# Gated layer with normalised projections, linear attention, convolution, merge and output norm

A Trainium2 kernel in raw Bass, and a series of changes to it. Each change is traced through the code, then its result is given.

The kernel streams weight chunks by DMA into a ring of four `RAW` slots; ScalarE copies each into the high half of a `WS` slot, VectorE writes the remainder into the low half, and TensorE multiplies them with the high and low parts of `U`. Eight gate trips and eight convolution trips of 32 chunks each are followed by eight merge trips and the output projection. The merge trips use a seven-product scheme for `N_SEVEN` = 6 block pairs, whose operand sums `seven_sums`, `seven_hi` and `seven_lo` place in `XT`, `SV` and part of `U` near the end of the last convolution trip. Most SBUF tensors are placed by hand, and those from `region_m` and `region_t` share bytes between phases. Engines are ordered only by counting semaphores such as `hi_ready`, `lo_ready`, `w_used`, `v_sums` and `consts`.

## The inputs

The reference program's inputs, by name, type and shape:

~~~text
x: float32 [1, 256, 4096]
norm_w: float32 [1, 4096]
w_in: float32 [1, 4096, 24576]
lb_logits: float32 [2, 2048]
hgrn_norm_w: float32 [1, 128]
conv_w: float32 [1, 3, 2048]
w_branch_a: float32 [1, 2048, 4096]
w_branch_b: float32 [1, 2048, 4096]
gate_bias: float32 [1, 2, 4096]
w_out: float32 [1, 4096, 4096]
final_norm_w: float32 [4096]
~~~

## The kernel

This version passes the check below. Parts that the changes do not touch are left out, as marked.

~~~python
import concourse.bass as bass
from concourse import mybir
from contextlib import ExitStack
F32 = mybir.dt.float32
F32R = mybir.dt.float32r
U32 = mybir.dt.uint32
ALU = mybir.AluOpType
ACT = mybir.ActivationFunctionType
AX = mybir.AxisListType
P = 128
T = 256
D = 4096
KT = D // P
BW = 2048
KB = BW // P
GW = 256
OW = 512
KC = 2
RING = 4
CD, CB = KT // KC, KB // KC
NP = BW // GW
NM = D // OW
XW = 512
XP = D // XW
XC = 1024
EARLY = (CD - RING) // 2
SLOTS = CD
PERIOD = 256
LEVELS = (1, 2, 4, 8, 16, 32, 64, 128)
EPS = 1e-6
BLOCK_QF, BLOCK_VG, BLOCK_CH, BLOCK_BG = slice(0, 2), slice(2, 4), slice(5, 7), slice(4, 8, 3)
G_A, G_B = 8 * BW, 8 * BW + D
X_WITH = {0: 0, 1: 1, 2: 2, 4: 3, 6: 4, 8: 5, 10: 6, 12: 7}
FQ_AT, CONV_AT, MERGED_AT = 24, 2, 3
BRANCH = 2 * CD
MERGE = 2 * CD + 2 * CB
CONV_CHUNK = NP * BRANCH
MERGE_CHUNK = 2 * CONV_CHUNK
OUT_CHUNK = MERGE_CHUNK + NM * MERGE
CONV_GROUP = 2 * NP
MERGE_GROUP = 2 * CONV_GROUP
OUT_GROUP = MERGE_GROUP + 4 * NM
KH = KT // 2
N_SEVEN = 6
M_BYTES = 32 * 1024
UNITS = []
for kind in "NNSNNSNSNNSNSNSN":
    n_so_far = sum(1 for other, _ in UNITS if other == kind)
    UNITS.append((kind, n_so_far if kind == "S" else N_SEVEN + n_so_far))
BLOCKS = [7 if kind == "S" else 4 for kind, _ in UNITS]
FIRST = [sum(BLOCKS[:u]) for u in range(len(UNITS))]
N_BLOCKS = sum(BLOCKS)
QRING = 11
LAST_S = max(u for u, (kind, _) in enumerate(UNITS) if kind == "S")
AHEAD_UNITS = 2
NORM_BATCHES = ((0, 8), (8, 16), (16, 24), (24, 28), (28, 32))
def build(nc, x, norm_w, w_in, lb_logits, hgrn_norm_w, conv_w, w_branch_a, w_branch_b,
          gate_bias, w_out, final_norm_w, out):
    ctx = ExitStack()
    with ctx:
        def sb(name, shape, dt=F32):
            return ctx.enter_context(nc.sbuf_tensor(name, shape, dt))
        def at(name, shape, offset, dt=F32):
            return nc.alloc_sbuf_tensor_at(name, shape, dt, offset=offset)
        def sem(name):
            return ctx.enter_context(nc.semaphore(name))
        base = (nc.sbuf_base + PERIOD - 1) // PERIOD * PERIOD
        region_u = base
        region_y = region_u + KT * 2 * T * 4
        region_r = region_y + 2 * KB * 2 * T * 4
        region_w = region_r + RING * KC * OW * 4
        region_m = region_w + RING * KC * 2 * OW * 4
        region_g = region_m + M_BYTES
        region_t = region_g + 2 * 2 * OW * 4
        region_end = region_t + 2 * (T + 2) * 4
        ctx.enter_context(nc.sbuf_tensor("arena", [P, (region_end - nc.sbuf_base + 3) // 4], F32))
        U = at("U", [P, KT, 2 * T], region_u, F32R)
        Y = at("Y", [P, 2 * KB, 2 * T], region_y, F32R)
        XS = at("XS", [P, 2, D], region_y)
        H = at("H", [P, 2, D], region_y)
        XR = at("XR", [P, 2, D], region_y + 2 * D * 4)
        QS = at("QS", [P, QRING, 2 * OW], region_w, F32R)
        QF = at("QF", [P, QRING, 2 * OW], region_w)
        RP = [at(f"RP{i}", [P, 4, OW], region_r + 2 * i * KC * OW * 4) for i in range(2)]
        WS = [QS[:, KC * i:KC * i + KC, :] for i in range(RING)]
        RAW = [RP[i // 2][:, i % 2 * KC:(i % 2 + 1) * KC, :] for i in range(RING)]
        region_v = region_m + (QRING - 2 * RING) * 2 * OW * 4
        XT = at("XT", [P, 3, N_SEVEN, P], region_m)
        SV = at("SV", [P, 3, N_SEVEN, 2 * P], region_v, F32R)
        SF32 = at("SF32", [P, 3, N_SEVEN, 2 * P], region_v)
        MB = [at(f"MB{i}", [P, 2, OW], region_v + i * 2 * OW * 4) for i in range(4)]
        NT = [at(f"NT{i}", [P, 8, T], region_y + i * 8 * T * 4) for i in range(2)]
        FW = at("FW", [P, D], region_m)
        SQA = at("SQA", [P, XW], region_m)
        SQD = at("SQD", [P, XW], region_m + 4 * XW)
        VEC1 = at("VEC1", [P, P], region_m + 8 * XW)
        VEC2 = at("VEC2", [P, P], region_m + 8 * XW + 4 * P)
        VEC0 = at("VEC0", [KT, P], region_m + 8 * XW + 8 * P)
        ONES = at("ONES", [P, P], region_m + 8 * XW + 12 * P)
        W2 = 2 * T
        VG = at("VG", [P, 2, 2 * T], region_m + 4 * W2)
        SF, SG, PRE, K, SUF = [at(n, [P, W2], region_m + 4 * W2 * (i + 3))
                               for i, n in enumerate(("SF", "SG", "PRE", "K", "SUF"))]
        QX = at("QX", [P, 4, 192], region_m + 32 * W2)
        scr = region_m + 32 * W2 + 16 * 192
        KL = at("KL", [P, 2, W2], scr)
        QR = at("QR", [P, 2, T], scr + 16 * T)
        AD = at("AD", [P, 4, P], scr + 24 * T)
        AO = at("AO", [P, 2, P], scr + 32 * T)
        O = at("O", [P, W2], scr + 36 * T)
        O2 = at("O2", [P, W2], scr + 44 * T)
        GA, GB = [at(n, [P, 2, OW], region_g + i * 2 * OW * 4) for i, n in enumerate(("GA", "GB"))]
        DG = at("DG", [P, T], region_g + 2 * OW * 4)
        CF, CSG, CSF, CK = [at(n, [P, 2, T], region_g + 4 * W2 * i) for i, n in enumerate(("CF", "CSG", "CSF", "CK"))]
        UP = at("UP", [P, 2, T + 2], region_t)
        TMP = at("TMP", [P, OW], region_t)
        RB = at("RB", [P, T], region_t)
        MASK = sb("MASK", [P, 6 * 64])
        IDN = sb("IDN", [P, P])
        NW = sb("NW", [P, KT])
        VT1 = sb("VT1", [P, 32])
        VT2 = sb("VT2", [P, 49])
        LB = sb("LB", [P, 16])
        OMLB = sb("OMLB", [P, 16])
        LT = sb("LT", [P, 48])
        SSQ = sb("SSQ", [P, 2, NM])
        ST = sb("ST", [P, 20])
        RS = sb("RS", [P, 5, 4])
        EPT = sb("EPT", [P, 1])
        HW0 = VT2[:, 48:49]
        PS = [ctx.enter_context(nc.psum_tensor(f"PS{i}", [P, 2, OW], F32)) for i in range(2)]
        QL = ctx.enter_context(nc.psum_tensor("QL", [P, 4, 512], F32))
        SC = [QL[:, 0, :], QL[:, 1, :]]
        OB, SS = QL[:, 2, :], QL[:, 3, :]
        M_DRAM = nc.dram_tensor("merged_rows", (NM, P, 2, OW), F32, kind="Internal").ap()
        XB = [b[:, 0:T] for b in (PS[1][:, 0, :], PS[1][:, 1, :], SC[0], SC[1], OB, SS)]
        EPS_WRITTEN, IDN_WRITTEN, N_CONSTS = 1, 3, 19
        raw_loaded = [sem(f"raw_loaded{i}") for i in range(RING)]
        hi_ready = sem("hi_ready")
        lo_ready = sem("lo_ready")
        w_used = sem("w_used")
        drained = sem("drained")
        x_loaded = [sem(f"x_loaded{i}") for i in range(XP)]
# ... lines 144 to 146 left out
        vec_loaded = sem("vec_loaded")
        consts = sem("consts")
        x_sq = sem("x_sq")
        x_var = sem("x_var")
# ... lines 151 to 163 left out
        v_sums = sem("v_sums")
        v_hi = sem("v_hi")
        v_ready = sem("v_ready")
        t_sum = sem("t_sum")
# ... lines 168 to 201 left out
        OUT_PIECES = [(0, 0, out_dve, 1), (0, 1, out_act, 1), (0, 2, out_dve, 2), (0, 3, out_act, 2),
                      (1, 0, out_dve, 3), (1, 1, out_act, 3), (1, 2, out_dve, 4), (1, 3, out_act, 4)]
        def inv_rms(b):
            return ST[:, 12 + b:13 + b]
        def pair(t):
            return t[:, :].rearrange("p (t n) -> p t n", t=2)
        def runs(first, count):
            first %= QRING
            head = min(count, QRING - first)
            return [(first, head, 0)] + ([(0, count - head, head)] if count > head else [])
        block = ctx.enter_context(nc.Block())
        @block.sync
        def _(sp):
            sp.dma_start(VEC0[:, :], norm_w.rearrange("a (k p) -> (a k) p", p=P)).then_inc(gain_loaded, 16)
            def load_x(j):
                cols = slice(j * XW, (j + 1) * XW)
                sp.dma_start(XS[:, :, cols], x[0, :, cols].rearrange("(b p) c -> p b c", p=P)).then_inc(x_loaded[j], 16)
            def rows(c):
                return slice(c * KC * P, (c + 1) * KC * P)
# ... lines 221 to 229 left out
            def load_wide(w, col, c, chunk):
                s = c % RING
                sp.wait_ge(lo_ready, chunk - (RING - 1))
                src = w[rows(c), bass.ds(col, OW)]
                sp.dma_start(RAW[s][:, :, :], src.rearrange("(k p) c -> p k c", p=P)).then_inc(raw_loaded[s], 16 * KC)
            def load_vectors():
                sp.dma_start(VEC1[0:32, :], lb_logits.rearrange("a (k p) -> (a k) p", p=P)).then_inc(vec_loaded, 16)
                sp.dma_start(VEC2[0:48, :], conv_w.rearrange("a b (k p) -> (a b k) p", p=P)).then_inc(vec_loaded, 16)
                sp.dma_start(VEC2[48:49, :], hgrn_norm_w).then_inc(vec_loaded, 16)
            def branch(i, kinds, chunk0, first=False):
                for n, blocks in enumerate(kinds):
                    for c in range(CD):
                        if first and n == 0:
                            if c in X_WITH:
                                load_x(X_WITH[c])
                            if c == CD - 1:
                                load_vectors()
                        load_pair(blocks, i, c, chunk0 + BRANCH * i + n * CD + c,
                                  free=not (first and n == 0 and c < RING))
# ... lines 249 to 253 left out
            def load_gates(i, k, c, chunk):
                s = c % RING
                src = w_in[0][k * P:(k + 1) * P, G_A:G_A + 2 * D].rearrange("p (g c) -> p g c", c=D)
                sp.wait_ge(lo_ready, chunk - (RING - 1))
                sp.dma_start(RAW[s][:, :, :], src[:, :, bass.ds((i + 1) * OW - OW, OW)]).then_inc(raw_loaded[s], 16 * KC)
            def merge(i, first=False, last=False):
                chunk = MERGE_CHUNK + MERGE * i
# ... lines 261 to 274 left out
                for n, w in enumerate((w_branch_a, w_branch_b)):
                    for c in range(CB):
                        load_wide(w[0], (i + 1) * OW - OW, c, chunk + 2 * CD + n * CB + c)
                        at_c = n * CB + c
                        if last and at_c >= 4 and at_c % 2 == 0:
                            for m in ((0, 1, 2, 3) if at_c == 4 else (at_c // 2 + 1,) if at_c < 12 else ()):
                                if m == 0:
                                    sp.wait_ge(w_used, chunk + 2 * CD)
                                if m >= 4:
                                    sp.wait_ge(m_turned, m - 3)
# ... lines 285 to 289 left out
            with sp.Fori(0, NM // 2) as i:
                for n in range(2):
# ... lines 292 to 294 left out
                    if n == 0:
                        sp.wait_ge(w_used, OUT_CHUNK)
                        sp.wait_ge(m_ready, NM)
                    cols = bass.ds(col, OW)
# ... lines 299 to 306 left out
        def _(pool):
            pool.memset(EPT[:, :], EPS).then_inc(consts, 1)
            pool.memset(IDN[:, :], 0.0).then_inc(consts, 1)
            pool.wait_ge(consts, 2)
            pool.affine_select(out=IDN[:, :], in_=IDN[:, :], compare_op=ALU.not_equal, fill=1.0, base=0,
                               pattern=[[-1, P]], channel_multiplier=1).then_inc(consts, 1)
            pool.memset(MASK[:, :], 1.0).then_inc(consts, 1)
            pool.memset(AD[:, :, :], 0.0).then_inc(consts, 1)
            pool.memset(KL[:, :, :], 0.0).then_inc(consts, 1)
            pool.memset(ONES[:, :], 1.0).then_inc(consts, 1)
            pool.wait_ge(consts, 7)
            for n, m in enumerate(LEVELS[:6]):
                v = MASK[:, n * 64:(n + 1) * 64].rearrange("p (j r) -> p j r", r=m)
                pool.affine_select(out=v, in_=v, compare_op=ALU.is_ge, fill=0.0, base=0,
                                   pattern=[[-2 * m, 64 // m], [0, m]], channel_multiplier=1).then_inc(consts, 1)
                pool.wait_ge(consts, 8 + 2 * n)
                pool.affine_select(out=v, in_=v, compare_op=ALU.is_ge, fill=0.0, base=m - 1,
                                   pattern=[[2 * m, 64 // m], [0, m]], channel_multiplier=-1).then_inc(consts, 1)
        @block.scalar
        def _(act):
            act.wait_ge(consts, EPS_WRITTEN)
            act.activation(ST[:, 19:20], EPT[:, :], ACT.Sqrt)
            def hi(chunk, s, free=True):
                act.wait_ge(raw_loaded[s], (chunk - s) * (16 * KC // RING) + 16 * KC)
                if free:
                    act.wait_ge(w_used, chunk - (RING - 1))
                act.activation(WS[s][:, :, 0:OW], RAW[s][:, :, :], ACT.Copy).then_inc(hi_ready, 1)
            act.wait_ge(gain_out, 1)
            for c in range(CD):
                for k in range(KC * c, KC * (c + 1)):
                    act.wait_ge(x_turned, k + 1)
                    act.activation(U[:, k, 0:T], XB[k % len(XB)], ACT.Copy, scale=NW[:, k:k + 1]).then_inc(u_hi, 1)
                hi(c, c % RING, free=c >= RING)
                if c % 2 == 1:
# ... lines 341 to 345 left out
            def attention(a, slot):
                if slot == 1:
                    act.wait_ge(drained, 2 * a + 2)
                    act.activation(pair(SG), VG[:, :, T:2 * T], ACT.Sigmoid).then_inc(gate_g, 1)
                if slot == 11:
                    act.wait_ge(o_done, a + 1)
                    for g in range(4):
                        act.activation(O2[:, g * P:(g + 1) * P], OB[:, g * P:(g + 1) * P], ACT.Square,
                                       accum_out=RS[:, 4, g:g + 1])
                    act.drain()
                    act.activation(RS[:, 0, :], RS[:, 4, :], ACT.Sqrt, bias=EPT[:, :],
                                   scale=1.0 / P).then_inc(std_ready, 1)
            def gates(i):
                for h in range(2):
                    one = bass.ds(i * 2 + h, 1)
                    act.activation(PRE[:, h * T:(h + 1) * T], SF[:, h * T:(h + 1) * T], ACT.Identity,
                                   scale=OMLB[:, one], bias=LB[:, one])
                act.drain()
                act.activation(K[:, :], PRE[:, :], ACT.Copy, scale=-1.0, bias=1.0).then_inc(gate_f, 1)
            def norm_hi(n):
                act.wait_ge(u_scaled, n + 1)
                a, b = NORM_BATCHES[n]
                act.activation(U[:, a:b, 0:T], NT[n % 2][:, 0:b - a, :], ACT.Copy).then_inc(u_norm_hi, 1)
            def seven_hi():
                act.wait_ge(v_sums, 1)
                act.activation(SV[:, :, :, 0:P], SF32[:, :, :, P:2 * P], ACT.Copy)
                act.activation(U[:, 0:N_SEVEN, P:T], XT[:, 2, :, :], ACT.Copy).then_inc(v_hi, 1)
            def branch(i, chunk0, a=None, first=False, is_conv=False, last=False):
                for slot in range(SLOTS):
                    for c in (2 * slot, 2 * slot + 1):
                        if not (first and slot < EARLY):
                            hi(chunk0 + BRANCH * i + c + RING, c % RING)
                    if first and slot in (11, 13, 15):
                        norm_hi((slot - 11) // 2)
                    if last and slot == 11:
                        seven_hi()
                    if a is not None:
                        attention(a, slot)
                    if first and slot == 3:
                        act.wait_ge(x_var, 1)
                        act.activation(ST[:, 10:12], ST[:, 8:10], ACT.Sqrt, bias=EPT[:, :], scale=1.0 / D).then_inc(x_std, 1)
                    if first and slot == 10:
                        act.wait_ge(lb_shift, 1)
                        act.activation(LT[:, 0:32], LT[:, 0:32], ACT.Exp).then_inc(lb_exp, 1)
                    if not is_conv and slot == 13:
                        act.wait_ge(fq_turned, i + 1)
                        act.activation(SF[:, :], SC[0][:, :], ACT.Sigmoid)
                    if not is_conv and slot == 14:
                        act.drain()
                        if a is None:
                            act.wait_ge(lb_ready, 1)
                        else:
                            act.wait_ge(level_ready, 8 * a + 8)
                        gates(i)
                    if is_conv and slot == 7:
                        act.wait_ge(w_used, chunk0 + BRANCH * i + CD)
                        act.wait_ge(drained, CONV_GROUP + 2 * i)
                        act.activation(CSF[:, :, :], PS[0][:, :, T:2 * T], ACT.Sigmoid).then_inc(gate_c, 1)
                    if is_conv and slot == 15:
                        act.wait_ge(w_used, chunk0 + BRANCH * i + 2 * CD)
                        act.wait_ge(drained, CONV_GROUP + 2 * i + 1)
                        act.activation(CSF[:, :, :], PS[1][:, :, 0:T], ACT.Copy).then_inc(gate_c, 1)
                if first:
                    norm_hi(3)
                    norm_hi(4)
# ... lines 411 to 417 left out
            def block_free(i, n):
                if n >= QRING:
                    act.wait_ge(block_used, (N_BLOCKS - 1) * i + (n - QRING + 1))
            def seven(i, u, n_th):
                chunk, n = MERGE_CHUNK + MERGE * i + 2 * u, FIRST[u]
                s = 2 * u % RING
                for t in (s, s + 1):
                    act.wait_ge(raw_loaded[t], (chunk - s) * (16 * KC // RING) + 16 * KC)
                block_free(i, n + 2)
                for q, count, done in runs(n, 3):
                    op = act.activation(QS[:, q:q + count, 0:OW], RP[s // 2][:, 1 + done:1 + done + count, :], ACT.Copy)
                op.then_inc(hi_ready, 2)
                for m in range(2):
                    act.wait_ge(t_sum, 2 * N_SEVEN * i + (2 * n_th + m + 1))
                    for q, count, _ in runs(n + 3 + 2 * m, 2):
                        op = act.activation(QS[:, q:q + count, 0:OW], QF[:, q:q + count, OW:2 * OW], ACT.Copy)
                    op.then_inc(t_hi, 1)
            def plain(i, u, h):
                c = 2 * u + h
                chunk, n, s = MERGE_CHUNK + MERGE * i + c, FIRST[u] + 2 * h, c % RING
                act.wait_ge(raw_loaded[s], (chunk - s) * (16 * KC // RING) + 16 * KC)
                block_free(i, n + 1)
                for q, count, done in runs(n, 2):
                    op = act.activation(QS[:, q:q + count, 0:OW], RAW[s][:, done:done + count, :], ACT.Copy)
                op.then_inc(hi_ready, 1)
            def after_gates(i, c):
                slots = (2 * c, 2 * c + 1)
                n = max(m for m in range(N_BLOCKS) if m % QRING in slots)
                if n < N_BLOCKS - 1:
                    act.wait_ge(block_used, (N_BLOCKS - 1) * i + (n + 1))
                    hi(MERGE_CHUNK + MERGE * i + 2 * CD + c, c, free=False)
                else:
                    hi(MERGE_CHUNK + MERGE * i + 2 * CD + c, c)
            def merge(i, first=False, last=False):
                chunk = MERGE_CHUNK + MERGE * i
                group = MERGE_GROUP + 4 * i
                act.wait_ge(v_ready, 1)
                n_th = 0
                for u, (kind, _) in enumerate(UNITS):
# ... lines 457 to 475 left out
            def turned_hi(n):
                act.wait_ge(m_turned, n + 1)
                for j in range(2):
                    op = act.activation(U[:, 4 * n + 2 * j:4 * n + 2 * j + 2, 0:T], pair(SC[j]), ACT.Copy)
                op.then_inc(m_hi, 1)
# ... lines 481 to 501 left out
            for b in range(2):
# ... lines 503 to 506 left out
                for half, c, done, _ in OUT_PIECES:
                    if half == b and done is out_act:
                        piece = H[:, b, c * XC:(c + 1) * XC]
                        act.activation(piece, piece, ACT.Copy, scale=inv_rms(b)).then_inc(out_act, 1)
        @block.vector
        def _(dve):
            def after():
                dve.drain()
# ... lines 515 to 527 left out
            def lo(chunk, s):
                dve.wait_ge(hi_ready, chunk + 1)
                dve.tensor_tensor(WS[s][:, :, OW:2 * OW], RAW[s][:, :, :], WS[s][:, :, 0:OW],
                                  ALU.subtract).then_inc(lo_ready, 1)
            for c in range(CD):
                for k in range(KC * c, KC * (c + 1)):
                    dve.wait_ge(u_hi, k + 1)
                    dve.scalar_tensor_tensor(U[:, k, T:2 * T], XB[k % len(XB)], NW[:, k:k + 1], U[:, k, 0:T],
                                             ALU.mult, ALU.subtract).then_inc(u_ready, 1)
                lo(c, c % RING)
                if c % 2 == 1:
# ... lines 539 to 551 left out
                rstd(ST[:, 12:14], ST[:, 10:12], ST[:, 14:16], ST[:, 16:18])
                after()
                for b in range(2):
                    op = dve.tensor_scalar(DG[:, b * P:(b + 1) * P], IDN[:, :], inv_rms(b), None, ALU.mult)
                op.then_inc(rms_ready, 1)
            def norm_scale(n):
                a, b = NORM_BATCHES[n]
                t = NT[n % 2][:, 0:b - a, :]
                dve.wait_ge(w_used, CD + (b + 1) // KC)
                after()
                dve.tensor_tensor(t, U[:, a:b, 0:T], U[:, a:b, T:2 * T], ALU.add)
                after()
                dve.tensor_tensor(t, t, RB[:, :].unsqueeze(1).broadcast_to([P, b - a, T]), ALU.mult).then_inc(u_scaled, 1)
            def norm_lo(n):
                a, b = NORM_BATCHES[n]
                dve.wait_ge(u_norm_hi, n + 1)
                dve.tensor_tensor(U[:, a:b, T:2 * T], NT[n % 2][:, 0:b - a, :], U[:, a:b, 0:T], ALU.subtract).then_inc(u_norm, 1)
            def seven_sums():
                def whole(dst, k, b):
                    cols = slice(b * P, (b + 1) * P)
                    dve.tensor_tensor(dst, U[:, k:k + N_SEVEN, cols], U[:, k:k + N_SEVEN, T + b * P:T + (b + 1) * P], ALU.add)
                x11, x21, x22 = [XT[:, n, :, :] for n in range(3)]
                s2, s3, s4 = [SF32[:, n, :, P:2 * P] for n in range(3)]
                x12 = s4
                whole(x11, 0, 0)
                whole(x12, KH, 0)
                whole(x21, 0, 1)
                whole(x22, KH, 1)
                after()
                dve.tensor_tensor(x22, x21, x22, ALU.subtract)
                dve.tensor_tensor(s3, x11, x21, ALU.subtract)
                after()
                dve.tensor_tensor(s2, x22, x11, ALU.subtract)
                after()
                dve.wait_ge(w_used, MERGE_CHUNK - CD + (N_SEVEN + 1) // KC)
                dve.tensor_tensor(s4, x12, s2, ALU.add).then_inc(v_sums, 1)
            def seven_lo():
                dve.wait_ge(v_hi, 1)
                dve.tensor_tensor(SV[:, :, :, P:2 * P], SF32[:, :, :, P:2 * P], SV[:, :, :, 0:P], ALU.subtract)
                dve.tensor_tensor(U[:, 0:N_SEVEN, T + P:2 * T], XT[:, 2, :, :], U[:, 0:N_SEVEN, P:T], ALU.subtract).then_inc(v_ready, 1)
                after()
            def lower_bounds():
                dve.wait_ge(vec_turned, 1)
                dve.tensor_copy(VT1[:, :], SC[1][:, 0:32])
                dve.tensor_copy(VT2[:, :], SC[1][:, 32:81])
                after()
                dve.tensor_tensor(LT[:, 32:48], VT1[:, 0:16], VT1[:, 16:32], ALU.max)
                after()
                dve.tensor_tensor(LT[:, 0:16], VT1[:, 0:16], LT[:, 32:48], ALU.subtract)
                dve.tensor_tensor(LT[:, 16:32], VT1[:, 16:32], LT[:, 32:48], ALU.subtract).then_inc(lb_shift, 1)
                dve.wait_ge(consts, N_CONSTS)
                dve.wait_ge(lb_exp, 1)
                dve.tensor_tensor(LT[:, 32:48], LT[:, 0:16], LT[:, 16:32], ALU.add)
                after()
                dve.reciprocal(LT[:, 32:48], LT[:, 32:48])
                after()
                dve.tensor_tensor(LB[:, :], LT[:, 0:16], LT[:, 32:48], ALU.mult)
                after()
                dve.tensor_scalar(OMLB[:, :], LB[:, :], -1.0, 1.0, ALU.mult, ALU.add).then_inc(lb_ready, 1)
            def halves(t, m):
                v = t.rearrange("p (n two m) -> p n two m", two=2, m=m)
                return v[:, :, 0, :], v[:, :, 1, :]
# ... lines 614 to 668 left out
            def attention(a, slot):
# ... lines 670 to 691 left out
                if slot == 14:
# ... lines 693 to 697 left out
                    after()
                    dve.tensor_tensor(ys[:, :, T:2 * T], pair(O), ys[:, :, 0:T], ALU.subtract).then_inc(y_ready, 1)
            def convolve(a, step, factor, u, held=False):
                if step == 0:
# ... lines 702 to 718 left out
                if step == 2:
# ... lines 720 to 723 left out
                    after()
                    dve.tensor_tensor(ys[:, :, T:2 * T], CK[:, :, :], ys[:, :, 0:T], ALU.subtract).then_inc(y_ready, 1)
                    after()
            def scaled(dst, src):
                for b in range(2):
                    op = dve.tensor_scalar(dst[:, b, :], src[:, b, :], inv_rms(b), None, ALU.mult)
                return op
            def take(dst, src, first):
                return scaled(dst, src) if first else dve.tensor_copy(dst[:, :, :], src[:, :, :])
            def branch(i, chunk0, a=None, first=False, is_conv=False, conv_of=None, last=False):
                for slot in range(SLOTS):
                    for c in (2 * slot, 2 * slot + 1):
                        if a is not None and c == 2 * slot + 1 and 2 <= slot < 10:
                            dve.wait_ge(level_done, 8 * a + slot - 1)
                        if not (first and slot < EARLY):
                            lo(chunk0 + BRANCH * i + c + RING, c % RING)
                    if first and slot == 3:
                        x_rms()
                    if first and slot == 9:
                        dve.wait_ge(rms_spread, 1)
                        dve.tensor_copy(RB[:, :], SC[0][:, 0:T])
                    if first and slot == 10:
                        lower_bounds()
                    if first and slot in (10, 12, 14):
                        norm_scale((slot - 10) // 2)
                    if first and slot in (11, 13, 15):
                        norm_lo((slot - 11) // 2)
                    if last and slot == 10:
                        seven_sums()
                    if last and slot == 12:
                        seven_lo()
                    if a is not None:
                        attention(a, slot)
                    if conv_of is not None and 2 <= slot < 5:
                        convolve(conv_of, slot - 2, SC[1], SC[0])
                    if slot == 7:
                        after()
                        dve.wait_ge(w_used, chunk0 + BRANCH * i + CD)
                        if is_conv:
                            dve.wait_ge(gate_c, 2 * i + 1)
                            dve.tensor_tensor(CF[:, :, :], PS[0][:, :, T:2 * T], CSF[:, :, :], ALU.mult)
                            after()
                            dve.tensor_tensor(CF[:, :, :], PS[0][:, :, 0:T], CF[:, :, :], ALU.mult).then_inc(drained, 1)
                        else:
                            take(GA, PS[0], first).then_inc(drained, 1)
                        after()
                    if slot == 14 and not is_conv:
                        dve.wait_ge(fq_turned, i + 1)
                        dve.tensor_copy(QX[:, :, 0:P], SC[1][:, :].rearrange("p (g x) -> p g x", g=4))
                    if slot == 15:
                        after()
                        dve.wait_ge(w_used, chunk0 + BRANCH * i + 2 * CD)
                        if is_conv:
                            dve.wait_ge(gate_c, 2 * i + 2)
                            dve.tensor_tensor(CSG[:, :, :], PS[1][:, :, T:2 * T], CSF[:, :, :], ALU.mult).then_inc(drained, 1)
                        else:
                            take(VG, PS[1], first).then_inc(drained, 1)
                        after()
                if first:
                    norm_scale(3)
                    norm_lo(3)
                    norm_scale(4)
                    norm_lo(4)
# ... lines 787 to 793 left out
            def seven(i, u, n_th):
# ... lines 795 to 798 left out
                for t in (s, s + 1):
                    dve.wait_ge(raw_loaded[t], (chunk - s) * (16 * KC // RING) + 16 * KC)
                if n + 6 >= QRING:
                    dve.wait_ge(block_used, (N_BLOCKS - 1) * i + (n + 6 - QRING + 1))
# ... lines 803 to 815 left out
                for m in range(2):
                    dve.wait_ge(t_hi, 2 * N_SEVEN * i + (2 * n_th + m + 1))
                    for q, count, _ in runs(n + 3 + 2 * m, 2):
                        op = dve.tensor_tensor(QS[:, q:q + count, OW:2 * OW], QF[:, q:q + count, OW:2 * OW],
                                               QS[:, q:q + count, 0:OW], ALU.subtract)
                    op.then_inc(t_ready, 1)
            def plain(i, u, h):
                c = 2 * u + h
                chunk, n, s = MERGE_CHUNK + MERGE * i + c, FIRST[u] + 2 * h, c % RING
                dve.wait_ge(hi_ready, chunk + 1)
                for q, count, done in runs(n, 2):
                    op = dve.tensor_tensor(QS[:, q:q + count, OW:2 * OW], RAW[s][:, done:done + count, :],
                                           QS[:, q:q + count, 0:OW], ALU.subtract)
                op.then_inc(lo_ready, 1)
# ... lines 830 to 846 left out
            def gates_late(i):
                dve.wait_ge(w_used, MERGE_CHUNK + MERGE * i + 2 * CD)
                dve.tensor_tensor(GA[:, :, :], QL[:, 0:2, :], GA[:, :, :], ALU.add)
                dve.tensor_tensor(GB[:, :, :], QL[:, 2:4, :], GB[:, :, :], ALU.add).then_inc(drained, 1)
            def turned_lo(n):
                dve.wait_ge(m_hi, n + 1)
                for j in range(2):
                    k = slice(4 * n + 2 * j, 4 * n + 2 * j + 2)
                    op = dve.tensor_tensor(U[:, k, T:2 * T], pair(SC[j]), U[:, k, 0:T], ALU.subtract)
                op.then_inc(m_ready, 1)
            def merge(i, first=False, last=False):
# ... lines 858 to 870 left out
                for c in range(2 * CB + RING):
# ... lines 872 to 878 left out
                    if c == CB - 1 + RING:
                        dve.wait_ge(w_used, chunk + 2 * CD + CB)
                        dve.wait_ge(merge_gate, 2 * i + 1)
                        dve.tensor_tensor(GA[:, :, :], PS[0][:, :, :], GA[:, :, :], ALU.mult).then_inc(drained, 1)
                dve.wait_ge(w_used, chunk + MERGE)
                dve.wait_ge(merge_gate, 2 * i + 2)
                dve.tensor_tensor(GB[:, :, :], PS[1][:, :, :], GB[:, :, :], ALU.mult).then_inc(drained, 1)
# ... lines 886 to 892 left out
            def output(i, first=False, last=False):
                for n in range(2):
# ... lines 895 to 900 left out
                    cols = bass.ds((i * 2 + n + 1) * OW - OW, OW)
                    dve.wait_ge(w_used, OUT_CHUNK + 2 * CD * i + CD * (n + 1))
                    dve.wait_ge(xr_loaded[n], i * 32 + 32)
                    if not (first and n == 0):
# ... lines 905 to 938 left out
        def _(pe):
            pe.wait_ge(consts, IDN_WRITTEN)
            pe.wait_ge(gain_loaded, 16)
            pe.transpose(PS[0][:, 0, 0:KT], VEC0[:, :], IDN[0:KT, 0:KT]).then_inc(gain_turned, 1)
            def turn_x(k):
                if k % (XW // P) == 0:
                    pe.wait_ge(x_loaded[k // (XW // P)], 16)
                if k >= len(XB):
                    pe.wait_ge(u_ready, k - len(XB) + 1)
                for b in range(2):
                    op = pe.transpose(XB[k % len(XB)][:, b * P:(b + 1) * P], XS[:, b, k * P:(k + 1) * P], IDN[:, :])
                op.then_inc(x_turned, 1)
# ... lines 951 to 963 left out
            def turn(bank, blocks, done):
                for g, block in enumerate(blocks):
                    op = pe.transpose(bank[:, g * P:(g + 1) * P], block, IDN[:, :])
                op.then_inc(done, 1)
# ... lines 968 to 999 left out
            def turn_fq(i, first):
                pe.wait_ge(drained, 2 * i + 1)
                if first:
                    pe.wait_ge(lb_ready, 1)
                blocks = [GA[:, b, h * P:(h + 1) * P] for h in range(4) for b in range(2)]
                for g in range(4):
                    pe.transpose(SC[1][:, g * P:(g + 1) * P], blocks[g], IDN[:, :])
                turn(SC[0], blocks[4:], fq_turned)
            def turn_conv(a, factor, u):
                pe.wait_ge(drained, CONV_GROUP + 2 * a + 2)
                blocks = [(h, b) for h in range(2) for b in range(2)]
                for g, (h, b) in enumerate(blocks):
                    pe.transpose(factor[:, g * P:(g + 1) * P], CF[:, b, h * P:(h + 1) * P], IDN[:, :])
                turn(u, [CSG[:, b, h * P:(h + 1) * P] for h, b in blocks], conv_turned)
            def turn_merged(i, rows):
                blocks = [rows[:, b, t * P:(t + 1) * P] for t in range(4) for b in range(2)]
                for g in range(4):
                    pe.transpose(SC[0][:, g * P:(g + 1) * P], blocks[g], IDN[:, :])
                turn(SC[1], blocks[4:], m_turned)
            def turn_vectors():
                pe.wait_ge(vec_loaded, 48)
                pe.transpose(SC[1][:, 0:32], VEC1[0:32, :], IDN[0:32, 0:32])
                pe.transpose(SC[1][:, 32:81], VEC2[0:49, :], IDN[0:49, 0:49]).then_inc(vec_turned, 1)
            def group(chunk0, n0, n_chunks, left, k_start, par, gidx, between, free=True, x_first=False, normed=False):
                if free:
                    pe.wait_ge(drained, gidx - 1)
                for c in range(n_chunks):
                    if x_first:
                        for k in range(KC * (c + 1), min(KC * (c + 2), KT)):
                            turn_x(k)
                        pe.wait_ge(u_ready, KC * (c + 1))
                    at_chunk = n0 + c
                    if normed:
                        for n, (a, _) in enumerate(NORM_BATCHES):
                            if a == KC * c:
                                pe.wait_ge(u_norm, n + 1)
                    pe.wait_ge(lo_ready, chunk0 + at_chunk + 1)
                    product(par, at_chunk % RING, left[:, k_start:k_start + n_chunks * KC, :], c * KC,
                            n_chunks * KC).then_inc(w_used, 1)
                    between(at_chunk)
            def branch(i, chunk0, group0, a=None, first=False, is_conv=False, conv_of=None):
                def between(c):
                    if a is not None:
                        attention(a, c)
                    if first and c == CD + 1:
                        turn_vectors()
                    if first and c == CD + 1:
                        pe.wait_ge(consts, 7)
                        pe.wait_ge(rms_ready, 1)
                        pe.matmul(SC[0][:, 0:T], ONES[:, :], DG[:, :], start=True, stop=True).then_inc(rms_spread, 1)
                    if not is_conv and c == FQ_AT:
                        turn_fq(i, first)
                    if conv_of is not None and c == CONV_AT:
                        turn_conv(conv_of, SC[1], SC[0])
                for n in range(2):
                    group(chunk0 + BRANCH * i, n * CD, CD, U, 0, n, group0 + 2 * i + n, between,
                          free=not first, x_first=first and n == 0,
                          normed=chunk0 == 0 and n == 0 and not first)
            branch(0, 0, 0, first=True)
            with pe.Fori(1, NP) as i:
                branch(i, 0, 0, a=i - 1)
            branch(0, CONV_CHUNK, CONV_GROUP, a=NP - 1, is_conv=True)
            with pe.Fori(1, NP) as i:
                branch(i, CONV_CHUNK, CONV_GROUP, is_conv=True, conv_of=i - 1)
            def three(bank, top, low, q, start, stop):
                w = QS[:, q % QRING, :]
                pe.matmul(bank, top, w[:, 0:OW], start=start, stop=False)
                pe.matmul(bank, top, w[:, OW:2 * OW], start=False, stop=False)
                return pe.matmul(bank, low, w[:, 0:OW], start=False, stop=stop)
            def halves_of(k, b):
                return U[:, k, b * P:(b + 1) * P], U[:, k, T + b * P:T + (b + 1) * P]
            def summed(n, j):
                return SV[:, n, j, 0:P], SV[:, n, j, P:2 * P]
            def plain(i, u, j):
                chunk, n = MERGE_CHUNK + MERGE * i + 2 * u, FIRST[u]
                final = u == len(UNITS) - 1
                for h in range(2):
                    pe.wait_ge(lo_ready, chunk + h + 1)
                    for g in range(2):
# ... lines 1079 to 1081 left out
                        if final and h == 1 and g == 1:
                            op.then_inc(w_used, 2 * CD)
                        else:
                            op.then_inc(block_used, 1)
            def seven(i, u, j, n_th):
                chunk, n = MERGE_CHUNK + MERGE * i + 2 * u, FIRST[u]
                start, stop = n_th == 0, n_th == N_SEVEN - 1
                pe.wait_ge(lo_ready, chunk + 2)
                three(PS[0][:, 0, :], *halves_of(j, 0), n, start, stop).then_inc(block_used, 1)
                three(QL[:, 0, :], *summed(2, j), n + 1, False, False).then_inc(block_used, 1)
                three(QL[:, 2, :], *halves_of(KH + j, 0), n + 2, False, False).then_inc(block_used, 1)
                pe.wait_ge(t_ready, 2 * N_SEVEN * i + (2 * n_th + 1))
                three(PS[1][:, 1, :], *halves_of(j, 1), n + 3, start, stop).then_inc(block_used, 1)
                three(PS[1][:, 0, :], *summed(1, j), n + 4, start, stop).then_inc(block_used, 1)
                pe.wait_ge(t_ready, 2 * N_SEVEN * i + (2 * n_th + 2))
                three(PS[0][:, 1, :], *summed(0, j), n + 5, start, stop).then_inc(block_used, 1)
                three(QL[:, 3, :], *halves_of(KH + j, 1), n + 6, False, False).then_inc(block_used, 1)
            def gates(i, first):
                pe.wait_ge(v_ready, 1)
                pe.wait_ge(y_ready, 2 * NP - 1)
                pe.wait_ge(drained, MERGE_GROUP + 4 * i - 2)
# ... lines 1103 to 1135 left out
            def output(i, first=False, last=False):
                for n in range(1 if last else 2):
                    pe.wait_ge(drained, OUT_GROUP + 2 * i + n - 1)
                    for c in range(CD):
# ... lines 1140 to 1142 left out
                        pe.wait_ge(lo_ready, at_chunk + 1)
                        product(n, c % RING, U, c * KC, KT).then_inc(w_used, 1)
                        if first and n == 0 and c == MERGED_AT:
                            pe.wait_ge(merged, NM)
# ... lines 1147 to 1154 left out
            for c in range(CD - RING):
                pe.wait_ge(lo_ready, chunk0 + c + 1)
                product(1, c % RING, U, c * KC, KT).then_inc(w_used, 1)
            for b in range(2):
                for c in range(CD - RING, CD):
# ... lines 1160 to 1163 left out
_INS = ["x", "norm_w", "w_in", "lb_logits", "hgrn_norm_w", "conv_w", "w_branch_a", "w_branch_b",
        "gate_bias", "w_out", "final_norm_w"]
def kernel(**inputs):
# ... lines 1167 to 1172 left out
    for name in _INS:
        a = np.ascontiguousarray(inputs[name])
        arrays[f"in_{name}"] = a
        args.append(nc.dram_tensor(f"in_{name}", a.shape, mb.dt.from_np(a.dtype), kind="ExternalInput").ap())
    out = nc.dram_tensor("out_dram", (1, T, D), F32, kind="ExternalOutput").ap()
# ... lines 1178 to 1181 left out
~~~

## The check

Each version is built for the chip and then run in the instruction-level simulator with its race detector on. The run must end, and the outputs must be finite and agree with the reference within bounds. A version can fail by a data race (a PSUM bank conflict among them), a semaphore race, a deadlock, NaN or inf, wrong values, a read of memory that it has not written, or a refusal by the build. The simulator fills memory that was never written with NaN and refuses most reads of bytes that still belong to an earlier tile.

## Change 1, to the kernel above

This one passes the check and is taken as given; a later change starts from it.

~~~diff
--- before.py
+++ after.py
@@ -85,7 +85,7 @@
         WS = [QS[:, KC * i:KC * i + KC, :] for i in range(RING)]
         RAW = [RP[i // 2][:, i % 2 * KC:(i % 2 + 1) * KC, :] for i in range(RING)]
         region_v = region_m + (QRING - 2 * RING) * 2 * OW * 4
-        XT = at("XT", [P, 3, N_SEVEN, P], region_m)
+        XT = at("XT", [P, 4, N_SEVEN, P], region_m)
         SV = at("SV", [P, 3, N_SEVEN, 2 * P], region_v, F32R)
         SF32 = at("SF32", [P, 3, N_SEVEN, 2 * P], region_v)
         MB = [at(f"MB{i}", [P, 2, OW], region_v + i * 2 * OW * 4) for i in range(4)]
@@ -114,7 +114,7 @@
         CF, CSG, CSF, CK = [at(n, [P, 2, T], region_g + 4 * W2 * i) for i, n in enumerate(("CF", "CSG", "CSF", "CK"))]
         UP = at("UP", [P, 2, T + 2], region_t)
         TMP = at("TMP", [P, OW], region_t)
-        RB = at("RB", [P, T], region_t)
+        RB = sb("RB", [P, T])
         MASK = sb("MASK", [P, 6 * 64])
         IDN = sb("IDN", [P, P])
         NW = sb("NW", [P, KT])
@@ -369,7 +369,7 @@
             def seven_hi():
                 act.wait_ge(v_sums, 1)
                 act.activation(SV[:, :, :, 0:P], SF32[:, :, :, P:2 * P], ACT.Copy)
-                act.activation(U[:, 0:N_SEVEN, P:T], XT[:, 2, :, :], ACT.Copy).then_inc(v_hi, 1)
+                act.activation(U[:, 0:N_SEVEN, P:T], XT[:, 3, :, :], ACT.Copy).then_inc(v_hi, 1)
             def branch(i, chunk0, a=None, first=False, is_conv=False, last=False):
                 for slot in range(SLOTS):
                     for c in (2 * slot, 2 * slot + 1):
@@ -570,9 +570,8 @@
                 def whole(dst, k, b):
                     cols = slice(b * P, (b + 1) * P)
                     dve.tensor_tensor(dst, U[:, k:k + N_SEVEN, cols], U[:, k:k + N_SEVEN, T + b * P:T + (b + 1) * P], ALU.add)
-                x11, x21, x22 = [XT[:, n, :, :] for n in range(3)]
+                x11, x12, x21, x22 = [XT[:, n, :, :] for n in range(4)]
                 s2, s3, s4 = [SF32[:, n, :, P:2 * P] for n in range(3)]
-                x12 = s4
                 whole(x11, 0, 0)
                 whole(x12, KH, 0)
                 whole(x21, 0, 1)
@@ -583,12 +582,12 @@
                 after()
                 dve.tensor_tensor(s2, x22, x11, ALU.subtract)
                 after()
-                dve.wait_ge(w_used, MERGE_CHUNK - CD + (N_SEVEN + 1) // KC)
+                dve.wait_ge(w_used, MERGE_CHUNK - CD + N_SEVEN // KC)
                 dve.tensor_tensor(s4, x12, s2, ALU.add).then_inc(v_sums, 1)
             def seven_lo():
                 dve.wait_ge(v_hi, 1)
                 dve.tensor_tensor(SV[:, :, :, P:2 * P], SF32[:, :, :, P:2 * P], SV[:, :, :, 0:P], ALU.subtract)
-                dve.tensor_tensor(U[:, 0:N_SEVEN, T + P:2 * T], XT[:, 2, :, :], U[:, 0:N_SEVEN, P:T], ALU.subtract).then_inc(v_ready, 1)
+                dve.tensor_tensor(U[:, 0:N_SEVEN, T + P:2 * T], XT[:, 3, :, :], U[:, 0:N_SEVEN, P:T], ALU.subtract).then_inc(v_ready, 1)
                 after()
             def lower_bounds():
                 dve.wait_ge(vec_turned, 1)
~~~

## Change 2, on top of change 1

This one passes the check and is taken as given; later changes start from it.

~~~diff
--- before.py
+++ after.py
@@ -42,7 +42,6 @@
 OUT_GROUP = MERGE_GROUP + 4 * NM
 KH = KT // 2
 N_SEVEN = 6
-M_BYTES = 32 * 1024
 UNITS = []
 for kind in "NNSNNSNSNNSNSNSN":
     n_so_far = sum(1 for other, _ in UNITS if other == kind)
@@ -70,7 +69,7 @@
         region_r = region_y + 2 * KB * 2 * T * 4
         region_w = region_r + RING * KC * OW * 4
         region_m = region_w + RING * KC * 2 * OW * 4
-        region_g = region_m + M_BYTES
+        region_g = region_m + 32 * 1024
         region_t = region_g + 2 * 2 * OW * 4
         region_end = region_t + 2 * (T + 2) * 4
         ctx.enter_context(nc.sbuf_tensor("arena", [P, (region_end - nc.sbuf_base + 3) // 4], F32))
@@ -582,7 +581,7 @@
                 after()
                 dve.tensor_tensor(s2, x22, x11, ALU.subtract)
                 after()
-                dve.wait_ge(w_used, MERGE_CHUNK - CD + N_SEVEN // KC)
+                dve.wait_ge(w_used, MERGE_CHUNK - CD + (N_SEVEN + 1) // KC)
                 dve.tensor_tensor(s4, x12, s2, ALU.add).then_inc(v_sums, 1)
             def seven_lo():
                 dve.wait_ge(v_hi, 1)
~~~

## Change 3, on top of change 2

~~~diff
--- before.py
+++ after.py
@@ -113,7 +113,7 @@
         CF, CSG, CSF, CK = [at(n, [P, 2, T], region_g + 4 * W2 * i) for i, n in enumerate(("CF", "CSG", "CSF", "CK"))]
         UP = at("UP", [P, 2, T + 2], region_t)
         TMP = at("TMP", [P, OW], region_t)
-        RB = sb("RB", [P, T])
+        RB = at("RB", [P, T], region_t)
         MASK = sb("MASK", [P, 6 * 64])
         IDN = sb("IDN", [P, P])
         NW = sb("NW", [P, KT])
@@ -581,7 +581,7 @@
                 after()
                 dve.tensor_tensor(s2, x22, x11, ALU.subtract)
                 after()
-                dve.wait_ge(w_used, MERGE_CHUNK - CD + (N_SEVEN + 1) // KC)
+                dve.wait_ge(w_used, MERGE_CHUNK - CD + N_SEVEN // KC)
                 dve.tensor_tensor(s4, x12, s2, ALU.add).then_inc(v_sums, 1)
             def seven_lo():
                 dve.wait_ge(v_hi, 1)
~~~

The change places `RB` at `region_t` instead of allocating it with `sb`, and writes the `w_used` term in `seven_sums` as `N_SEVEN // KC`. Two things are to be checked: whether every read of `RB` in `norm_scale` is ordered before `UP` or `TMP` writes those bytes, and whether the `w_used` count covers every product reading the `U` blocks that `seven_hi` overwrites.

`RB` takes 1024 bytes at `region_t`, shared with `UP` and `TMP`. VectorE fills all of it at slot 9 of the `first` branch and reads it in `norm_scale` at slots 10, 12 and 14 and twice after the slots. From slot 9 on, that branch runs `lo`, `lower_bounds`, `norm_scale`, `norm_lo`, `take` and the copy into `QX`, whose destinations all lie outside `region_t`. `a` and `conv_of` are unset, and `x_rms` came at slot 3.

The fifth multiply with `RB` raises `u_scaled` to 5. `norm_hi(4)` on ScalarE waits for that 5, and `norm_lo(4)` on VectorE waits for `u_norm_hi` 5. Both queues are strict FIFO, as the Trainium skill ("PSUM — Partial Sum Buffer") states, so what either engine writes in later trips follows the last read of `RB`.

`N_SEVEN // KC` is 6 // 2 = 3, equal to 7 // 2. The wait for 512 - 16 + 3 = 499 spans chunks 0 to 498, and chunks 496, 497 and 498 are the last to read `U` blocks 0 to 5 before they are overwritten.

Verdict: it passes the check.

Result: the version passed the check.

## Change 4, on top of change 2

~~~diff
--- before.py
+++ after.py
@@ -368,7 +368,7 @@
             def seven_hi():
                 act.wait_ge(v_sums, 1)
                 act.activation(SV[:, :, :, 0:P], SF32[:, :, :, P:2 * P], ACT.Copy)
-                act.activation(U[:, 0:N_SEVEN, P:T], XT[:, 3, :, :], ACT.Copy).then_inc(v_hi, 1)
+                act.activation(U[:, 0:N_SEVEN, P:T], XT[:, 2, :, :], ACT.Copy).then_inc(v_hi, 1)
             def branch(i, chunk0, a=None, first=False, is_conv=False, last=False):
                 for slot in range(SLOTS):
                     for c in (2 * slot, 2 * slot + 1):
@@ -581,7 +581,7 @@
                 after()
                 dve.tensor_tensor(s2, x22, x11, ALU.subtract)
                 after()
-                dve.wait_ge(w_used, MERGE_CHUNK - CD + (N_SEVEN + 1) // KC)
+                dve.wait_ge(w_used, MERGE_CHUNK - CD + N_SEVEN // KC)
                 dve.tensor_tensor(s4, x12, s2, ALU.add).then_inc(v_sums, 1)
             def seven_lo():
                 dve.wait_ge(v_hi, 1)
~~~

The change makes `seven_hi` copy plane 2 of `XT` into `U` instead of plane 3, and writes the `w_used` term in `seven_sums` as `N_SEVEN // KC`. Two things are to be checked: whether `seven_hi` rounds into `U` the same `XT` values that `seven_lo` subtracts from, and whether the `w_used` count covers every product reading the `U` blocks that `seven_hi` overwrites.

Plane 2 of `XT` is `x21` and plane 3 is `x22`, which `dve.tensor_tensor(x22, x21, x22, ALU.subtract)` makes final. Both are written before `v_sums` rises, and `seven_sums` does not rewrite plane 2. `seven_hi` now stores the rounded `x21` in `U[:, 0:N_SEVEN, P:T]`. `seven_lo`, after `v_hi`, computes plane 3 minus `U[:, 0:N_SEVEN, P:T]`, that is, minus what `U` really holds.

The sources differ, yet high plus low is still the final `x22`, because the low part absorbs the difference. `three` adds high times both weight halves and low times the high weight half. The product it omits, low times low, now pairs a full-sized low part with a weight's rounding remainder. Together with the rounding of that low part into `F32R`, this costs precision and replaces no operand.

The term `N_SEVEN // KC` is 3, as 7 // 2 was, so the wait asks for 496 + 3 = 499. Blocks 0 to 5 of `U` are read two per chunk by chunks 496, 497 and 498, and 499 increments include all three.

Verdict: it passes the check.

Result: the version passed the check.

## Change 5, on top of change 2

~~~diff
--- before.py
+++ after.py
@@ -581,12 +581,12 @@
                 after()
                 dve.tensor_tensor(s2, x22, x11, ALU.subtract)
                 after()
-                dve.wait_ge(w_used, MERGE_CHUNK - CD + (N_SEVEN + 1) // KC)
+                dve.wait_ge(w_used, MERGE_CHUNK - CD + N_SEVEN // KC)
                 dve.tensor_tensor(s4, x12, s2, ALU.add).then_inc(v_sums, 1)
             def seven_lo():
                 dve.wait_ge(v_hi, 1)
                 dve.tensor_tensor(SV[:, :, :, P:2 * P], SF32[:, :, :, P:2 * P], SV[:, :, :, 0:P], ALU.subtract)
-                dve.tensor_tensor(U[:, 0:N_SEVEN, T + P:2 * T], XT[:, 3, :, :], U[:, 0:N_SEVEN, P:T], ALU.subtract).then_inc(v_ready, 1)
+                dve.tensor_tensor(U[:, 0:N_SEVEN, T + P:2 * T], XT[:, 2, :, :], U[:, 0:N_SEVEN, P:T], ALU.subtract).then_inc(v_ready, 1)
                 after()
             def lower_bounds():
                 dve.wait_ge(vec_turned, 1)
~~~

The change makes `seven_lo` form the low part in `U` from plane 2 of `XT` instead of plane 3, and writes the `w_used` term as `N_SEVEN // KC`. Two things are to be checked: whether the `w_used` count covers every product reading the `U` blocks that `seven_hi` overwrites, and whether the high and low parts in `U` together represent the final `x22`.

The wait evaluates to `MERGE_CHUNK - CD + N_SEVEN // KC` = 512 - 16 + 3 = 499, and 7 // 2 is also 3. In the gate and convolution trips each product raises `w_used` by 1 and reads two blocks of `U`. In the last group of those trips, chunks 496, 497 and 498 read blocks 0 to 5, so 499 increments cover every product that reads what `seven_hi` overwrites. This place holds.

In `seven_sums` plane 2 of `XT` is `x21` and plane 3 is `x22`. The line `dve.tensor_tensor(x22, x21, x22, ALU.subtract)` leaves in plane 3 the difference of `x21` and the sum loaded by `whole(x22, KH, 1)`. `seven_hi` rounds plane 3 into `U[:, 0:N_SEVEN, P:T]`. `seven_lo` then stores plane 2 minus that rounded value.

High plus low is therefore `x21`, without the subtraction of the `KH` blocks. `seven` on TensorE feeds this pair, as `halves_of(j, 1)`, to `PS[1][:, 1, :]` for six blocks in every merge trip. A whole operand is missing from those products, far more than a rounding remainder, and the gate sums come out wrong.

Verdict: it gives wrong values.

Result: the version gave wrong values.

~~~text
output 0 (1, 256, 4096): relative error 3.416e-01 (under 2e-2 is asked for); farthest at (0, 115, 260): -1.9805363416671753 for -17.267623901367188
~~~

## Change 6, on top of change 2

~~~diff
--- before.py
+++ after.py
@@ -78,11 +78,11 @@
         XS = at("XS", [P, 2, D], region_y)
         H = at("H", [P, 2, D], region_y)
         XR = at("XR", [P, 2, D], region_y + 2 * D * 4)
+        WS = [at(f"WS{i}", [P, KC, 2 * OW], region_w + i * KC * 2 * OW * 4, F32R) for i in range(RING)]
+        RAW = [at(f"RAW{i}", [P, KC, OW], region_r + i * KC * OW * 4) for i in range(RING)]
         QS = at("QS", [P, QRING, 2 * OW], region_w, F32R)
         QF = at("QF", [P, QRING, 2 * OW], region_w)
         RP = [at(f"RP{i}", [P, 4, OW], region_r + 2 * i * KC * OW * 4) for i in range(2)]
-        WS = [QS[:, KC * i:KC * i + KC, :] for i in range(RING)]
-        RAW = [RP[i // 2][:, i % 2 * KC:(i % 2 + 1) * KC, :] for i in range(RING)]
         region_v = region_m + (QRING - 2 * RING) * 2 * OW * 4
         XT = at("XT", [P, 4, N_SEVEN, P], region_m)
         SV = at("SV", [P, 3, N_SEVEN, 2 * P], region_v, F32R)
@@ -581,7 +581,7 @@
                 after()
                 dve.tensor_tensor(s2, x22, x11, ALU.subtract)
                 after()
-                dve.wait_ge(w_used, MERGE_CHUNK - CD + (N_SEVEN + 1) // KC)
+                dve.wait_ge(w_used, MERGE_CHUNK - CD + N_SEVEN // KC)
                 dve.tensor_tensor(s4, x12, s2, ALU.add).then_inc(v_sums, 1)
             def seven_lo():
                 dve.wait_ge(v_hi, 1)
@@ -1042,7 +1042,6 @@
                     if first and c == CD + 1:
                         turn_vectors()
                     if first and c == CD + 1:
-                        pe.wait_ge(consts, 7)
                         pe.wait_ge(rms_ready, 1)
                         pe.matmul(SC[0][:, 0:T], ONES[:, :], DG[:, :], start=True, stop=True).then_inc(rms_spread, 1)
                     if not is_conv and c == FQ_AT:
~~~

The change makes `WS` and `RAW` separately placed tensors, writes the `w_used` term as `N_SEVEN // KC`, and removes `pe.wait_ge(consts, 7)` before the matmul on `ONES`. Two things are to be checked: whether the `memset` of `ONES` is ordered before that matmul by the remaining semaphores, and whether each `WS` and `RAW` tensor covers the same bytes as its former view.

GpSimd raises `consts` to 1 for `EPT`, 2 and 3 for `IDN`, 4 for `MASK`, 5 for `AD`, 6 for `KL`, and 7 with `pool.memset(ONES[:, :], 1.0)`. TensorE's own wait at its start is `IDN_WRITTEN` = 3. The matmul on `ONES` stands behind `pe.wait_ge(rms_ready, 1)`, raised by a VectorE instruction that reads `IDN` and writes `DG`. VectorE's `dve.wait_ge(consts, N_CONSTS)` comes at slot 10, behind slot 9's `dve.wait_ge(rms_spread, 1)`, which this very matmul raises, so it cannot order the matmul. With the wait for 7 gone, the read of `ONES` is unordered against its `memset`: a data race.

`WS{i}` starts 8192 * i past `region_w` and `RAW{i}` 4096 * i past `region_r`, the bytes of the former views. As separate tensors they carry a second fault: `load_gates` fills `RAW[s]` while `seven` reads `RP[s // 2]`. The simulator refuses that read, though a chip would fetch the right bytes. Those lines serve `merge`, from chunk 512. The `ONES` matmul follows chunk 17 and is met first.

Verdict: it fails with a data race.

Result: the version failed with a data race.

~~~text
RaceCondition: Single-core race (core 0)
READ(ONES_81) without proper synchronization with prior op WRITE(ONES_81) which is Pool instruction #12, but this READ is only synchronized with Pool instructions through #8.
Prior Instruction I-1977 :  PL Memset out=[dt.float32@ONES_81_set:[[128, 128], [1, 128]]] mode=Const constant=1065353216  update:S[consts]++1
Current Instruction I-6581 :  PE Matmult wait:S[rms_ready]>=1 out=[dt.float32@QL_set:[[2048, 128], [1, 256]]] in=[dt.float32@DG_97_set:[[256, 128], [1, 256]], dt.float32@ONES_81_set:[[128, 128], [1, 128]]] start_tensor_calc=True stop_tensor_calc=True tile_size=(128, 128) tile_position=(0, 0)  update:S[rms_spread]++1
~~~

## Change 7, on top of change 2

~~~diff
--- before.py
+++ after.py
@@ -569,8 +569,9 @@
                 def whole(dst, k, b):
                     cols = slice(b * P, (b + 1) * P)
                     dve.tensor_tensor(dst, U[:, k:k + N_SEVEN, cols], U[:, k:k + N_SEVEN, T + b * P:T + (b + 1) * P], ALU.add)
-                x11, x12, x21, x22 = [XT[:, n, :, :] for n in range(4)]
+                x11, x21, x22 = [XT[:, n, :, :] for n in range(3)]
                 s2, s3, s4 = [SF32[:, n, :, P:2 * P] for n in range(3)]
+                x12 = s4
                 whole(x11, 0, 0)
                 whole(x12, KH, 0)
                 whole(x21, 0, 1)
@@ -581,7 +582,7 @@
                 after()
                 dve.tensor_tensor(s2, x22, x11, ALU.subtract)
                 after()
-                dve.wait_ge(w_used, MERGE_CHUNK - CD + (N_SEVEN + 1) // KC)
+                dve.wait_ge(w_used, MERGE_CHUNK - CD + N_SEVEN // KC)
                 dve.tensor_tensor(s4, x12, s2, ALU.add).then_inc(v_sums, 1)
             def seven_lo():
                 dve.wait_ge(v_hi, 1)
~~~

The change keeps `x12` in `s4`, puts `x11`, `x21` and `x22` in planes 0 to 2 of `XT`, and writes the `w_used` term as `N_SEVEN // KC`. Two things are to be checked: whether `s4` keeps `x12` intact until the add that reads it, and whether the `XT` plane read by `seven_hi` and `seven_lo` holds the final `x22`.

`x12` is `s4`, which is `SF32[:, 2, :, P:2 * P]`. After `whole(x12, KH, 0)` fills it, the next writes go to `x21`, `x22`, `s3` in plane 1 of `SF32` and `s2` in plane 0. The add `dve.tensor_tensor(s4, x12, s2, ALU.add)` is the first to touch plane 2 again, and `seven_hi` stays behind `v_sums`. `x12` is intact there, and the wait before it is still for 496 + 3 = 499.

`XT` is declared with four planes of 6 * 128 * 4 = 3072 bytes. The list now runs over `range(3)`, so the final `x22` sits in plane 2, bytes 6144 to 9216 of `region_m`. `seven_hi` and `seven_lo` still name `XT[:, 3, :, :]`, bytes 9216 to 12288, which `seven_sums` no longer writes. Those bytes were written through `SG`, at 8192 to 10240, and `PRE`, at 10240 to 12288.

ScalarE reaches the plane first, in the second activation of `seven_hi`. It reads bytes that still belong to `SG`, which the simulator refuses; a chip would take what `SG` and `PRE` last held for `x22`.

Verdict: it reads memory that it has not written, or goes out of bounds.

Result: the version read memory that it had not written, or went out of bounds.

~~~text
RuntimeError: Attempt to read data for sbuf tensor XT_58 (id: 16) accessed memory that's potentially conflicting with
  - SG_76 (line 63, 
~~~

## Change 8, on top of change 2

~~~diff
--- before.py
+++ after.py
@@ -581,7 +581,7 @@
                 after()
                 dve.tensor_tensor(s2, x22, x11, ALU.subtract)
                 after()
-                dve.wait_ge(w_used, MERGE_CHUNK - CD + (N_SEVEN + 1) // KC)
+                dve.wait_ge(w_used, MERGE_CHUNK - CD + N_SEVEN // KC)
                 dve.tensor_tensor(s4, x12, s2, ALU.add).then_inc(v_sums, 1)
             def seven_lo():
                 dve.wait_ge(v_hi, 1)
@@ -1042,7 +1042,6 @@
                     if first and c == CD + 1:
                         turn_vectors()
                     if first and c == CD + 1:
-                        pe.wait_ge(consts, 7)
                         pe.wait_ge(rms_ready, 1)
                         pe.matmul(SC[0][:, 0:T], ONES[:, :], DG[:, :], start=True, stop=True).then_inc(rms_spread, 1)
                     if not is_conv and c == FQ_AT:
~~~

The change removes `pe.wait_ge(consts, 7)` before the matmul that reads `ONES` and `DG`, and writes the `w_used` term in `seven_sums` as `N_SEVEN // KC`. Two things are to be checked: whether the `w_used` count covers every product reading the `U` blocks that `seven_hi` overwrites, and whether the `memset` of `ONES` is ordered before that matmul by the remaining semaphores.

`N_SEVEN // KC` is 6 // 2 = 3, the same as 7 // 2, so the wait in `seven_sums` remains 512 - 16 + 3 = 499. `U` blocks 0 to 5 are last read before the overwrite by chunks 496, 497 and 498, all within 499 increments of `w_used`. This place holds.

`pool.memset(ONES[:, :], 1.0)` is the instruction that brings `consts` to 7, after `EPT`, two steps on `IDN`, `MASK`, `AD` and `KL`. TensorE starts with `pe.wait_ge(consts, IDN_WRITTEN)`, which is 3. The matmul after chunk 17 now has `rms_ready` as its own wait, raised at VectorE's slot 3 by the instruction that scales `IDN` into `DG`. VectorE's wait for `N_CONSTS` = 19 is in `lower_bounds` at slot 10. Slot 9 first waits for `rms_spread`, which this matmul raises, so the count of 19 comes behind the matmul.

The Trainium skill ("Trainium Architecture — The Big Picture") states that engines synchronise only through semaphores. Being issued early on GpSimd therefore orders nothing, and the read of `ONES` races with its `memset`.

Verdict: it fails with a data race.

Result: the version failed with a data race.

~~~text
RaceCondition: Single-core race (core 0)
READ(ONES_73) without proper synchronization with prior op WRITE(ONES_73) which is Pool instruction #12, but this READ is only synchronized with Pool instructions through #8.
Prior Instruction I-1969 :  PL Memset out=[dt.float32@ONES_73_set:[[128, 128], [1, 128]]] mode=Const constant=1065353216  update:S[consts]++1
Current Instruction I-6573 :  PE Matmult wait:S[rms_ready]>=1 out=[dt.float32@QL_set:[[2048, 128], [1, 256]]] in=[dt.float32@DG_89_set:[[256, 128], [1, 256]], dt.float32@ONES_73_set:[[128, 128], [1, 128]]] start_tensor_calc=True stop_tensor_calc=True tile_size=(128, 128) tile_position=(0, 0)  update:S[rms_spread]++1
~~~
